# A change to a kernel

A Trainium2 kernel in Tile. Each change is traced through the code before it is run; then its result is given, and at the end why.

## The inputs

From the reference program:

~~~python
D_MODEL = 2048
BATCH = 1
SEQ = 256
DEPTH = 2
N_A = DEPTH // 2
N_B = DEPTH - N_A
M_HEADS = 8
M_QK_DIM = D_MODEL // 2 // M_HEADS
M_V_DIM = D_MODEL // M_HEADS
M_CHUNK = 64
GATE_SOFTCAP = 15.0
M_HQK = M_HEADS * M_QK_DIM
M_HV = M_HEADS * M_V_DIM
M_SPLITS = (M_HQK, 2 * M_HQK, 2 * M_HQK + M_HV, 2 * M_HQK + 2 * M_HV, 2 * M_HQK + 2 * M_HV + M_HEADS)
M_IN_COLS = 2 * M_HQK + 2 * M_HV + 2 * M_HEADS
A_HEADS = 8
A_QK_DIM = D_MODEL // (2 * A_HEADS)
A_V_DIM = 2 * A_QK_DIM
A_HQK = A_HEADS * 2 * A_QK_DIM
A_HV = A_HEADS * A_V_DIM
ROPE_DIM = A_QK_DIM // 4
ROPE_THETA = 500000.0
Q_BLOCK = 128
D_FF = ((8 * D_MODEL // 3 + 255) // 256) * 256
CONV_W = 3
EPS = 1e-6
kernel_name = "yoco_mlstm_diffattn_convffn"
_drawn_inputs = setup_inputs
def setup_inputs(seed: int = 0) -> dict:
    key = jax.random.key(seed)
    ks = jax.random.split(key, 32)
    f32 = jnp.float32
    nrm = lambda k, shape, scale: jax.random.normal(k, shape, f32) * scale
    gain = lambda k, shape: 1.0 + 0.05 * jax.random.normal(k, shape, f32)
    x = jax.random.normal(ks[0], (BATCH, SEQ, D_MODEL), f32)
    offset = jax.random.randint(ks[1], (BATCH, 1), 0, 4096, dtype=jnp.int32)
    positions = offset + jnp.arange(SEQ, dtype=jnp.int32)[None, :]
    fbias = jnp.linspace(3.0, 6.0, M_HEADS, dtype=f32)[None, :] + 0.1 * jax.random.normal(ks[5], (N_A, M_HEADS), f32)
    return {
        "x": x,
        "positions": positions,
        "a_norm": gain(ks[2], (N_A, D_MODEL)),
        "m_w_in": nrm(ks[3], (N_A, D_MODEL, M_IN_COLS), D_MODEL ** -0.5),
        "m_b_igate": nrm(ks[4], (N_A, M_HEADS), 0.1),
        "m_b_fgate": fbias,
        "m_w_hnorm": gain(ks[6], (N_A, M_HEADS, M_V_DIM)),
        "m_w_out": nrm(ks[7], (N_A, M_HV, D_MODEL), M_HV ** -0.5),
        "kv_norm": gain(ks[8], (D_MODEL,)),
        "w_kv": nrm(ks[9], (D_MODEL, A_HQK + A_HV), D_MODEL ** -0.5),
        "b_norm": gain(ks[10], (N_B, D_MODEL)),
        "w_q": nrm(ks[11], (N_B, D_MODEL, A_HQK), D_MODEL ** -0.5),
        "lam_q1": nrm(ks[12], (N_B, A_QK_DIM), 0.1),
        "lam_k1": nrm(ks[13], (N_B, A_QK_DIM), 0.1),
        "lam_q2": nrm(ks[14], (N_B, A_QK_DIM), 0.1),
        "lam_k2": nrm(ks[15], (N_B, A_QK_DIM), 0.1),
        "subln": gain(ks[16], (N_B, A_V_DIM)),
        "w_o": nrm(ks[17], (N_B, A_HV, D_MODEL), A_HV ** -0.5),
        "f_norm": gain(ks[18], (DEPTH, D_MODEL)),
        "w_up": nrm(ks[19], (DEPTH, D_MODEL, 2 * D_FF), D_MODEL ** -0.5),
        "conv_w": nrm(ks[20], (DEPTH, CONV_W, 2 * D_FF), CONV_W ** -0.5),
        "conv_b": nrm(ks[21], (DEPTH, 2 * D_FF), 0.01),
        "w_down": nrm(ks[22], (DEPTH, D_FF, D_MODEL), D_FF ** -0.5),
        "final_norm": gain(ks[23], (D_MODEL,)),
    }
def setup_inputs(seed=0):
    import zlib
    import numpy as np
    out = dict(_drawn_inputs(seed))
    spreads = {}
    factors = {'m_b_igate': 64.0, 'conv_b': 5.132}
    for name, (base, spread) in spreads.items():
        noise = np.random.default_rng([zlib.crc32(name.encode()), seed]).standard_normal(out[name].shape)
        drawn = base * np.exp(spread * noise) if base else spread * noise
        out[name] = __import__('jax').numpy.asarray(drawn.astype(out[name].dtype))
    for name, factor in factors.items():
        out[name] = (out[name] * factor).astype(out[name].dtype)
    return out
~~~

## The kernel

This version passes the check below. Parts that the changes do not touch are left out, as marked.

~~~python
import heapq
import math
from contextlib import ExitStack, contextmanager
import concourse.bass as bass
import concourse.tile as tile
from concourse import mybir
from concourse.masks import make_identity
from concourse._compat import with_exitstack
F32 = mybir.dt.float32
F32R = mybir.dt.float32r
BF16 = mybir.dt.bfloat16
I32 = mybir.dt.int32
AF = mybir.ActivationFunctionType
ALU = mybir.AluOpType
AX = mybir.AxisListType
PSUM = bass.MemoryType.PSUM
P = 128
D = 2048
T = 256
KD = D // P
HEADS = 8
QK = 128
VD = 256
HQK = HEADS * QK
HV = HEADS * VD
AQK = 2 * HEADS * QK
D_FF = 5632
FT = D_FF // P
CAP = 15.0
EPS = 1e-6
SCALE = QK ** -0.5
LAMBDA_INIT = 0.8 - 0.6 * math.exp(-0.3)
NEG = -1e30
G = 512
NG = D // G
RAW = 4
MIXED = (8, 16)
HL = 5
WARM, WARM_X = 28, 24
X_AT = (0, 2, 3, 5, 6, 8, 9)
SQ_AT = (6, 8, 10, 12)
CW = 256
WCOLS = 2048
INV_FREQ = [
    1.0, 0.44036659598350525, 0.1939227432012558, 0.08539710193872452,
    0.03760603070259094, 0.016560440883040428, 0.007292664609849453, 0.0032114461064338684,
    0.0014142135623842478, 0.0006227724370546639, 0.00027424818836152554, 0.00012076973507646471,
    5.3182957344688475e-05, 2.34199997066753e-05, 1.0313385246263351e-05, 4.541670477919979e-06,
]
def two_pi_parts(times):
    left, parts = 2.0 * math.pi * times, []
    for _ in range(2):
        unit = 2.0 ** (math.floor(math.log2(left)) - 10)
        parts.append(math.floor(left / unit) * unit)
        left -= parts[-1]
    return parts + [left]
@with_exitstack
def trunk(
    ctx: ExitStack,
    tc: tile.TileContext,
    freq, x, positions, a_norm, m_w_in, m_b_igate, m_b_fgate, m_w_hnorm, m_w_out,
    kv_norm, w_kv, b_norm, w_q, lam_q1, lam_k1, lam_q2, lam_k2, subln, w_o,
    f_norm, w_up, conv_w, conv_b, w_down, final_norm, out,
):
    nc = tc.nc
    act, dve, pool, pe = nc.scalar, nc.vector, nc.gpsimd, nc.tensor
    const = ctx.enter_context(tc.tile_pool(name="const", bufs=1))
    resid = ctx.enter_context(tc.tile_pool(name="resid", bufs=1))
    big = ctx.enter_context(tc.tile_pool(name="big", bufs=47))
    wpool = ctx.enter_context(tc.tile_pool(name="wpool", bufs=3))
    work = ctx.enter_context(tc.tile_pool(name="work", bufs=2))
    acc_ps = ctx.enter_context(tc.tile_pool(name="acc_ps", bufs=4, space=PSUM))
    sm_ps = ctx.enter_context(tc.tile_pool(name="sm_ps", bufs=4, space=PSUM))
    def block(dt, name, width=T):
        b = big.tile([P, 2 * T + 4], dt, tag="block", name=name)
        return b[:, :width], b[:, width:2 * width], b[:, :2 * width]
    def tmp(name, rows=P, dt=F32):
        return work.tile([rows, T], dt, tag="tmp", name=name, bufs=10)
    def small_ps(name):
        return sm_ps.tile([P, 512], F32, tag="sm", name=name)
    @contextmanager
    def as_written():
        traced = nc.cur_bb.bb.instructions
        before = {i.name for i in traced}
        yield
        last = {}
        for i in traced:
            if i.engine in (act.engine, dve.engine, pe.engine):
                if i.name not in before and i.engine in last:
                    tc.add_manual_dep(i, last[i.engine], mybir.DependencyInfo(mybir.DependencyClass.NoSync, mybir.DependencyReason.DATA), reason="as_written")
                last[i.engine] = i.name
    waiting, clock, loads = [], [0, 0], []
    def later(granules, fn):
        clock[1] += 1
        heapq.heappush(waiting, (clock[0] + granules, clock[1], fn))
    def tick():
        clock[0] += 1
        while waiting and waiting[0][0] <= clock[0]:
            heapq.heappop(waiting)[2]()
    warm, warm_ps = const.tile([P, P], BF16, name="warm"), small_ps("warm_ps")
    dve.memset(warm, 1.0)
    def keep_warm(n):
        for _ in range(n):
            done = pe.matmul(warm_ps[:, :P], warm, warm, start=True, stop=True)
        return done
    keep_warm(WARM)
    tc.keep_in_program_order(act.activation(work.tile([P, 1], F32, name="ahead", bufs=2), warm[:, 0:1], AF.Identity))
    ident = const.tile([P, P], F32, name="ident")
    make_identity(nc, ident)
    ident_r = const.tile([P, P], F32R, name="ident_r")
    dve.tensor_copy(ident_r, ident)
    both_r = const.tile([P, HEADS], F32R, name="both_r")
    dve.tensor_tensor(both_r, ident[:, :HEADS], ident[:, 32:32 + HEADS], op=ALU.add)
    ident_b = const.tile([P, P], BF16, name="ident_b")
    make_identity(nc, ident_b)
    ones = const.tile([P, P], F32, name="ones")
    pool.memset(ones, 1.0)
    half_pi = const.tile([P, 1], F32, name="half_pi")
    pool.memset(half_pi, math.pi / 2)
    mask_a = const.tile([P, 2 * P], BF16, name="mask_a")
    mask_s = const.tile([P, 2 * P], BF16, name="mask_s")
    for m, sign in ((mask_a, 1), (mask_s, -1)):
        pool.memset(m, 0.0)
        m = m.rearrange("p (a c) -> p a c", a=2)
        pool.affine_select(out=m, in_=m, pattern=[[0, 2], [-sign, P]], compare_op=ALU.is_ge, fill=NEG, base=0, channel_multiplier=sign)
    def rows_of(ap):
        return ap.rearrange("(r c) -> r c", c=P)
    def columns(sources, name, dma=None):
        n = sum(s.shape[0] for s in sources)
        cols = const.tile([P, n], F32, name=name)
        at = 0
        for s in sources:
            for r0 in range(0, s.shape[0], P):
                r = min(P, s.shape[0] - r0)
                rows = work.tile([P, P], F32, tag="rows", name="rows")
                (dma or nc.sync).dma_start(rows[:r], s[r0:r0 + r])
                ps = small_ps("cols_ps")
                pe.transpose(ps[:, :r], rows[:r, :], ident[:r, :r])
                dve.tensor_copy(cols[:, at:at + r], ps[:, :r])
                at += r
        return cols
    gain_a = columns([rows_of(a_norm[0])], "gain_a", nc.scalar)
    gate_b = const.tile([40, 1], F32, name="gate_b")
    pool.memset(gate_b, 0.0)
    half_h = const.tile([P, KD], F32, name="half_h")
    sub_g = const.tile([P, 2], F32, name="sub_g")
    ones_row = const.tile([40, T], F32, name="ones_row")
    pool.memset(ones_row, 1.0)
    G_KV, G_B, G_F0, G_F1, G_OUT, G_H, G_SUB, G_LAM = 0, 16, 32, 48, 64, 80, 96, 98
    gains = const.tile([P, 102], F32, name="gains")
    rows = const.tile([P, P], F32, name="rows")
    def parameters_in():
        with tc.issue_after(loads[-1].ins):
            parameter_loads()
    def parameter_loads():
        at = 0
        for a in (rows_of(kv_norm), rows_of(b_norm[0]), rows_of(f_norm[0]), rows_of(f_norm[1]), rows_of(final_norm),
                  rows_of(m_w_hnorm[0].rearrange("h v -> (h v)")), rows_of(subln[0]), lam_q1, lam_k1, lam_q2, lam_k2):
            nc.sync.dma_start(rows[at:at + a.shape[0]], a)
            at += a.shape[0]
    def gate_biases_in():
        with tc.issue_after(loads[-1].ins):
            nc.sync.dma_start(gate_b[0:8], m_b_igate.rearrange("o h -> h o"))
            nc.sync.dma_start(gate_b[32:40], m_b_fgate.rearrange("o h -> h o"))
    def parameters():
        ps = small_ps("cols_ps")
        pe.transpose(ps[:, :102], rows[:102, :], ident[:102, :102])
        dve.tensor_copy(gains, ps[:, :102])
        dve.tensor_scalar(half_h, gains[:, G_H:G_H + KD], 0.5, None, op0=ALU.mult)
        dve.tensor_scalar(sub_g, gains[:, G_SUB:G_SUB + 2], 1.0 - LAMBDA_INIT, None, op0=ALU.mult)
    stream = resid.tile([P, 2, D], F32, name="stream")
    class Norm:
        def __init__(self, gain_cols, name):
            self.cols, self.name = gain_cols, name
            self.r = self.rt = None
            self.kept = {}
            self.sets = [[None] * KD for _ in gain_cols]
            self.parts = work.tile([P, 2, NG], F32, tag="parts", name=f"parts_{name}")
        def squares(self, g):
            for t in range(2):
                act.activation(tmp("sq").bitcast(BF16), stream[:, t, g * G:(g + 1) * G], AF.Square, accum_out=self.parts[:, t, g:g + 1])
        def operands(self, i):
            ps = small_ps("turn_ps")
            for c in range(2):
                for t in range(2):
                    pe.transpose(ps[:, c * T + t * P:c * T + (t + 1) * P], stream[:, t, (i + c) * P:(i + c + 1) * P], ident)
            self.scaled(0, i, ps)
            if len(self.cols) > 1:
                self.kept[i] = block(F32, f"kept{i}")[2]
                act.activation(self.kept[i], ps, AF.Copy)
        def scaled(self, n, i, turned):
            cols, at = self.cols[n]
            for c in range(2):
                self.sets[n][i + c] = scaled_split(turned[:, c * T:(c + 1) * T], cols[:, at + i + c:at + i + c + 1], f"x_{self.name}_{i + c}")
        def second(self, i):
            self.scaled(1, i, self.kept.pop(i))
        def add(self, g):
            self.squares(g)
            for i in range(2):
                later(1, lambda i=i: self.operands(4 * g + 2 * i))
        def rstd(self, after=1):
            with tc.high_priority():
                v = work.tile([P, 2], F32, tag="v2", name="v2")
                dve.tensor_reduce(v, self.parts, axis=AX.X, op=ALU.add)
                dve.tensor_scalar(v, v, 1.0 / D, EPS, op0=ALU.mult, op1=ALU.add)
                self.rt = rsqrt(v, "rt", dve)
            later(after, self.spread)
        def spread(self):
            with tc.high_priority():
                ps = spread(self.rt)
                self.r = work.tile([P, T], F32, tag="rstd", name=f"rstd_{self.name}")
                dve.tensor_copy(self.r, ps[:, :T])
    def rsqrt(v, name, eng):
        i = work.tile([P, 2], I32, tag="rs_i", name="rs_i")
        u = work.tile([P, 2], F32, tag="rs_u", name="rs_u")
        y = work.tile([P, 2], F32, tag=name, name=name, bufs=3)
        dve.tensor_scalar(i, v.bitcast(I32), 1, None, op0=ALU.logical_shift_right)
        dve.tensor_scalar(y.bitcast(I32), i, -1.0, float(0x5F3759DF), op0=ALU.mult, op1=ALU.add)
        for _ in range(3):
            if eng is dve:
                eng.tensor_tensor(u, y, y, op=ALU.mult)
                eng.scalar_tensor_tensor(u, u, -0.5, v, op0=ALU.mult, op1=ALU.mult)
# ... lines 223 to 227 left out
            eng.tensor_tensor(y, y, u, op=ALU.mult)
        return y
    def spread(y):
        h = work.tile([P, 2], F32R, tag="sp_h", name="sp_h")
        l = work.tile([P, 2], F32R, tag="sp_l", name="sp_l")
        dve.tensor_copy(h, y)
        dve.tensor_tensor(l, y, h.bitcast(F32), op=ALU.subtract)
        ps = small_ps("spread_ps")
        for t in range(2):
            cs = slice(t * P, (t + 1) * P)
            pe.matmul(ps[:, cs], h[:, t:t + 1].broadcast_to([P, P]), ident_r, start=True, stop=False)
            pe.matmul(ps[:, cs], l[:, t:t + 1].broadcast_to([P, P]), ident_r, start=False, stop=True)
        return ps
    def split(value, name):
        h, l, hl = block(F32R, name)
        act.activation(h, value, AF.Copy)
        dve.tensor_tensor(l, value, h.bitcast(F32), op=ALU.subtract)
        return h, l, hl
    def scaled_split(ps, scale, name, width=T):
        h, l, hl = block(F32R, name, width)
        act.activation(h[:, :T], ps, AF.Identity, scale=scale)
        dve.scalar_tensor_tensor(l[:, :T], ps, scale, h[:, :T].bitcast(F32), op0=ALU.mult, op1=ALU.subtract)
        return h, l, hl
    spare = {}
    def split_weights(p, h_at, name):
        h, l, _ = block(F32R, f"{name}{h_at}")
        if h_at % 2 == 0:
            spare[name] = block(F32R, f"{name}{h_at}_2")
        hl = spare[name][h_at % 2]
        parts = ((h, l, slice(0, T)), (hl[:, :P], hl[:, P:], slice(T, T + P)))
        for a, _, cs in parts:
            act.activation(a, p[:, cs], AF.Copy)
        for a, b, cs in parts:
            dve.tensor_tensor(b, p[:, cs], a.bitcast(F32), op=ALU.subtract)
        return (h[:, :P], l[:, :P]), (h[:, P:], l[:, P:]), (hl[:, :P], hl[:, P:])
    def weighted(v, p):
        banks = []
        for t in range(2):
            ps = small_ps("val_ps")
            for s in range(t + 1):
                ph, pl = p[t + s]
                vh, vl, _ = v[s]
                for o, (a, b) in enumerate(((ph, vh), (ph, vl), (pl, vh))):
                    pe.matmul(ps[:, :vh.shape[1]], a, b, start=(s == 0 and o == 0), stop=(s == t and o == 2))
            banks.append(ps[:, :vh.shape[1]])
        return banks
    def squares(banks):
        m = work.tile([P, 2], F32, tag="ms", name="ms", bufs=3)
        for t, ps in enumerate(banks):
            act.activation(tmp("sq"), ps[:, :T], AF.Square, accum_out=m[:, t:t + 1])
        return m
    def normed_rows(banks, y, rows):
        for t, ps in enumerate(banks):
            act.activation(rows[t], ps[:, :T], AF.Identity, scale=y[:, t:t + 1])
        return rows
    def turn(rows, name):
        ps = small_ps(name)
        for n in range(2):
            for t in range(2):
                at = n * T + t * P
                pe.transpose(ps[:, at:at + P], rows[t][:, n * P:(n + 1) * P], ident)
        return ps
    def granule(w, c0, cw, k0, kn, raws, j, own=True):
        kc, hc = WCOLS // cw, WCOLS // cw // 2
        at, hc = k0 % kc, min(hc, kn - k0)
        if at == 0:
            raws[j] = wpool.tile([P, kc, cw], F32, tag="raw", name="raw", bufs=RAW)
            n = min(kc, kn - k0)
            loads.append(nc.sync.dma_start(raws[j][:, :n], w[k0 * P:(k0 + n) * P, c0:c0 + cw].rearrange("(k p) n -> p k n", p=P)))
        part = raws[j][:, at:at + hc]
        if not own:
            pairs = [block(F32R, "w2")[:2] for _ in range(hc)]
            for i, (h, l) in enumerate(pairs):
                act.activation(h, part[:, i], AF.Copy)
                dve.tensor_tensor(l, part[:, i], h.bitcast(F32), op=ALU.subtract)
            return pairs
        w2 = wpool.tile([P, WCOLS // cw // 2, 2, cw], F32R, tag="w2", name="w2", bufs=HL)
        act.activation(w2[:, :hc, 0], part, AF.Copy)
        dve.tensor_tensor(w2[:, :hc, 1], part, w2[:, :hc, 0].bitcast(F32), op=ALU.subtract)
        return [(w2[:, i, 0], w2[:, i, 1]) for i in range(hc)]
    def in_order(kn, hc, groups, lead, held=1):
        starts, groups = list(range(0, kn, hc)), list(groups)
        order = [(j, k) for j in groups[:lead] for k in starts[:-held]] + [(j, k) for j in groups[:lead] for k in starts[-held:]]
        return order + [(j, k) for j in groups[lead:] for k in starts], starts[-1]
    def gemm(xs, w, col0, pairs, evac, lead=1, narrow=()):
        kn = len(xs)
        order, last = in_order(kn, 4, pairs, lead)
        raws, accs = {}, {}
        for j, k0 in order:
            if k0 == 0:
                accs[j] = [acc_ps.tile([P, 2 * T], F32, tag="acc", name="acc") for _ in range(2)]
            ps = accs[j]
            halves = granule(w, col0 + j * CW, CW, k0, kn, raws, j)
            wide = j not in narrow
            for i, (wh, wl) in enumerate(halves):
                k = k0 + i
                xh, xl, xhl = xs[k]
                for n in range(2):
# ... lines 326 to 331 left out
                    for o, (a, b, to) in enumerate(ops):
                        pe.matmul(to, a, b, start=(k == 0 and o == 0), stop=(k == kn - 1 and o == len(ops) - 1))
            if k0 == last:
                done = accs.pop(j)
                if wide:
                    for p in done:
                        low = tmp("low")
                        act.activation(low, p[:, T:], AF.Copy)
                        dve.tensor_tensor(p[:, :T], p[:, :T], low, op=ALU.add)
                evac(j, [p[:, :T] for p in done])
            tick()
    def gemm_tokens(xs, w, col0, groups, evac, cw=G, lead=1):
        kn, hc = len(xs), WCOLS // cw // 2
        order, last = in_order(kn, hc, groups, lead, held=4 // hc)
        raws, accs = {}, {}
        for j, k0 in order:
            if k0 == 0:
                accs[j] = [acc_ps.tile([P, 2 * T], F32, tag="acc", name="acc")[:, :cw] for _ in range(2)]
            ps = accs[j]
            for i, (wh, wl) in enumerate(granule(w, col0 + j * cw, cw, k0, kn, raws, j)):
                k = k0 + i
                xh, xl, _ = xs[k]
                for t in range(2):
                    s = slice(t * P, (t + 1) * P)
                    for o, (a, b) in enumerate(((xh, wh), (xl, wh), (xh, wl))):
                        pe.matmul(ps[t], a[:, s], b, start=(k == 0 and o == 0), stop=(k == kn - 1 and o == 2))
            if k0 == last:
                evac(j, accs.pop(j))
            tick()
    def sevenths(w, c0, k0, j, raws):
        raw = wpool.tile([P, 4, G], F32, tag="raw", name="raw", bufs=RAW)
        loads.append(nc.sync.dma_start(raw, w[k0 * P:(k0 + 4) * P, c0:c0 + G].rearrange("(k p) n -> p k n", p=P)))
        b = raw.rearrange("p (a k) (c n) -> p a (k c) n", a=2, c=2)
        d = wpool.tile([P, 2, 4, T], F32, tag="raw", name="diff", bufs=RAW)
        dve.tensor_tensor(d[:, :, 0:2], b[:, :, 0:1].broadcast_to([P, 2, 2, T]), b[:, :, 1:3], op=ALU.subtract)
        dve.tensor_tensor(d[:, :, 2], b[:, :, 2], d[:, :, 0], op=ALU.subtract)
        dve.tensor_tensor(d[:, :, 3], b[:, :, 3], d[:, :, 2], op=ALU.subtract)
        pairs = []
        for a in range(2):
            out = []
            for src in (b[:, a, 1:4], d[:, a]):
                n = src.shape[1]
                w2 = wpool.tile([P, 4, 2, T], F32R, tag="w2", name="w2", bufs=HL)
                act.activation(w2[:, :n, 0], src, AF.Copy)
                dve.tensor_tensor(w2[:, :n, 1], src, w2[:, :n, 0].bitcast(F32), op=ALU.subtract)
                out += [(w2[:, i, 0], w2[:, i, 1]) for i in range(n)]
            pairs.append(out)
        return pairs
    def gemm_sevenths(xs, mixed, w, groups, evac, at):
        kn, raws = len(xs), {}
        last = max(mixed)
        for g in groups:
            a, b = (acc_ps.tile([P, 2 * T], F32, tag="acc", name="acc") for _ in range(2))
            c = d = None
            k0 = 0
            while k0 < kn:
                if k0 in at:
                    if c is None:
                        c, d = small_ps("mix"), small_ps("mix")
                    parts = sevenths(w, g * G, k0, g, raws)
                    for p, (b1, b2, b3, t1, t3, t2, t4) in enumerate(parts):
                        k = k0 + 2 * p
                        first, end = c is not None and k == at[0], k == at[-1] + 2
                        (x0h, x0l, _), (x1h, x1l, _) = xs[k], xs[k + 1]
                        s1, s2, s3, s4 = mixed[k]
                        lo, hi = slice(0, P), slice(P, T)
                        c0, c1 = slice(0, T), slice(T, 2 * T)
                        ops = (((x0h[:, lo], x0l[:, lo]), b1, c[:, c0], first),
                               ((x1h[:, lo], x1l[:, lo]), b3, a[:, c1], False),
                               (s4, b2, a[:, c0], False),
                               (s1, t1, d[:, c0], first),
                               (s3, t3, d[:, c1], False),
                               (s2, t2, c[:, c1], False),
                               ((x1h[:, hi], x1l[:, hi]), t4, b[:, c1], False))
                        for (sh, sl), (th, tl), to, start in ops:
                            for o, (u, v) in enumerate(((sh, th), (sl, th), (sh, tl))):
                                pe.matmul(to, u, v, start=start and o == 0, stop=end and o == 2 and to is not a and to is not b, skip_group_check=True)
                        if p == 0:
                            tick()
                    k0 += 4
                else:
                    for i, (wh, wl) in enumerate(granule(w, g * G, G, k0, kn, raws, g)):
                        xh, xl, _ = xs[k0 + i]
                        for t, ps in enumerate((a, b)):
                            s = slice(t * P, (t + 1) * P)
                            for o, (u, v) in enumerate(((xh, wh), (xl, wh), (xh, wl))):
                                pe.matmul(ps, u[:, s], v, start=(k0 + i == 0 and o == 0), stop=(k0 + i == kn - 1 and o == 2), skip_group_check=True)
                    k0 += 2
                tick()
            evac(g, (a, b), (c, d))
    def gemm_by_tokens(xs, w, col0, evac):
        kn, raws, halves = len(xs), {}, []
        ps = [acc_ps.tile([P, 2 * T], F32, tag="acc", name="acc")[:, :T] for _ in range(2)]
        for t in range(2):
            s = slice(t * P, (t + 1) * P)
            for k in range(kn):
                if t == 0 and k % 4 == 0:
                    halves += granule(w, col0, CW, k, kn, raws, 0, own=k < HL * 4)
                xh, xl, _ = xs[k]
                wh, wl = halves[k]
                for o, (a, b) in enumerate(((xh, wh), (xl, wh), (xh, wl))):
                    pe.matmul(ps[t], a[:, s], b, start=(k == 0 and o == 0), stop=(k == kn - 1 and o == 2))
                if k % 4 == 3 or k == kn - 1:
                    if k == kn - 1:
                        evac(t, ps[t])
                    tick()
    def mixed_in(g, mix):
        c, d = mix
        c0, c1 = slice(g * G, g * G + T), slice(g * G + T, (g + 1) * G)
        u = block(F32, "mixed")
        act.activation(u[0], c[:, T:], AF.Copy)
        dve.tensor_tensor(u[0], c[:, :T], u[0], op=ALU.add)
        dve.tensor_tensor(u[1], d[:, T:], u[0], op=ALU.add)
        dve.tensor_tensor(stream[:, 0, c1], c[:, :T], stream[:, 0, c1], op=ALU.add)
        dve.tensor_tensor(stream[:, 0, c0], stream[:, 0, c0], u[0], op=ALU.add)
        both = stream[:, 1, g * G:(g + 1) * G].rearrange("p (c n) -> p c n", c=2)
        dve.tensor_tensor(both, both, u[1].rearrange("p (o n) -> p o n", o=1).broadcast_to([P, 2, T]), op=ALU.add)
        dve.tensor_tensor(stream[:, :, c0], d[:, :T].rearrange("p (o n) -> p o n", o=1).broadcast_to([P, 2, T]), stream[:, :, c0], op=ALU.add)
    def residual(norm):
        def evac(g, ps, mix=None):
            if mix is not None:
                mixed_in(g, mix)
            for t in range(2):
                rows = stream[:, t, g * G:(g + 1) * G]
                dve.tensor_tensor(rows, ps[t], rows, op=ALU.add)
            if norm is not None:
                norm.add(g)
        return evac
    norm_a = Norm([(gain_a, 0)], "a")
    def first_product(evac):
        xs, w = norm_a.sets[0], m_w_in[0]
        n = HQK // P
        banks = [acc_ps.tile([P, 2 * T], F32, tag="acc", name="acc") for _ in range(n // 2)]
        ps = [banks[j // 2][:, j % 2 * T:(j % 2 + 1) * T] for j in range(n)]
        raw = {}
        def x_in(k):
            nc.sync.dma_start(stream[:, :, k * P:(k + 2) * P], x[0, :, k * P:(k + 2) * P].rearrange("(t p) c -> p t c", p=P))
        def w_in(k, kc, cols=slice(0, HQK)):
            loads.append(nc.sync.dma_start(raw[k][:, k % 2:k % 2 + kc, cols], w[k * P:(k + kc) * P, cols].rearrange("(k p) n -> p k n", p=P)))
        def loads_in(k):
            if k % 2 == 0:
                raw[k] = raw[k + 1] = wpool.tile([P, 2, HQK], F32, tag="raw", name="raw", bufs=RAW)
            if k == 0:
                for c in halves:
                    w_in(k, 1, c)
            elif k < 4:
                w_in(k, 1)
            elif k % 2 == 0:
                w_in(k, 2)
            if k in X_AT:
                x_in(2 + 2 * X_AT.index(k))
        def w_split(k):
            w2[k] = wpool.tile([P, 2, HQK], F32R, tag="w2", name="w2", bufs=HL)
            part = raw[k][:, k % 2]
            for c in (halves if k < 2 else (slice(0, HQK),)):
                act.activation(w2[k][:, 0, c], part[:, c], AF.Copy)
                dve.tensor_tensor(w2[k][:, 1, c], part[:, c], w2[k][:, 0, c].bitcast(F32), op=ALU.subtract)
        def products(k):
            xh, xl, _ = xs[k]
            for j in range(n):
                s = slice(j * P, (j + 1) * P)
                for o, (a, b) in enumerate(((w2[k][:, 0, s], xh), (w2[k][:, 0, s], xl), (w2[k][:, 1, s], xh))):
                    pe.matmul(ps[j], a, b, start=(k == 0 and o == 0 and j % 2 == 0), stop=(k == KD - 1 and o == 2), skip_group_check=True)
        halves, w2 = (slice(0, 512), slice(512, HQK)), {}
        x_in(0)
        for k in range(4):
# ... lines 498 to 519 left out
    def mlstm(norm):
# ... lines 521 to 523 left out
        rows = {}
        def gates():
            gw = wpool.tile([P, WCOLS], F32, tag="raw", name="gw", bufs=RAW)[:, :KD * 16].rearrange("p (k n) -> p k n", n=16)
            gate_w = wpool.tile([P, KD, 104], F32R, tag="w2", name="gate_w", bufs=HL)
            pool.memset(gate_w.bitcast(F32), 0.0)
            nc.sync.dma_start(gw, w[:, 2 * HQK + 2 * HV:].rearrange("(k p) n -> p k n", p=P))
            for a, b in ((0, 0), (8, 32)):
                act.activation(gate_w[:, :, b:b + 8], gw[:, :, a:a + 8], AF.Copy)
                dve.tensor_tensor(gate_w[:, :, 64 + b:72 + b], gw[:, :, a:a + 8], gate_w[:, :, b:b + 8].bitcast(F32), op=ALU.subtract)
            gps = small_ps("gps")
            for k in range(KD):
                pe.matmul(gps[:104], gate_w[:, k], xs[k][2], start=(k == 0), stop=(k == KD - 1))
            (z, e), (s, s2), (lf, c_row), (mx, m_row) = (block(F32, f"gate_{n}")[:2] for n in range(4))
            z, e, s, s2, lf = (a[:40] for a in (z, e, s, s2, lf))
            act.activation(e, gps[:40, T:], AF.Copy)
            act.activation(s, gps[64:104, :T], AF.Copy)
            dve.tensor_tensor(z, gps[:40, :T], e, op=ALU.add)
            dve.tensor_tensor(z, z, s, op=ALU.add)
            dve.tensor_tensor(z, z, norm.r[:40], op=ALU.mult)
            dve.tensor_scalar(z, z, gate_b, 1.0 / CAP, op0=ALU.add, op1=ALU.mult)
            act.activation(z, z, AF.Tanh)
            dve.tensor_scalar(z, z, CAP, None, op0=ALU.mult)
            act.activation(e[f], z[f], AF.Abs)
            act.activation(e[f], e[f], AF.Exp, scale=-1.0)
            dve.tensor_scalar(s[f], e[f], 2.0, None, op0=ALU.add)
            dve.reciprocal(s2[f], s[f])
            dve.tensor_tensor(s[f], e[f], s2[f], op=ALU.mult)
            dve.tensor_tensor(s2[f], s[f], s[f], op=ALU.mult)
            terms = [1.0 / (2 * n + 1) for n in range(9)]
            dve.tensor_scalar(lf[f], s2[f], terms[8], None, op0=ALU.mult)
            for n in range(7, 0, -1):
                dve.scalar_tensor_tensor(lf[f], lf[f], terms[n], s2[f], op0=ALU.add, op1=ALU.mult)
            dve.scalar_tensor_tensor(lf[f], lf[f], 1.0, s[f], op0=ALU.add, op1=ALU.mult)
            dve.tensor_scalar(e[f], z[f], 0.0, None, op0=ALU.min)
            dve.scalar_tensor_tensor(lf[f], lf[f], -2.0, e[f], op0=ALU.mult, op1=ALU.add)
            dve.tensor_tensor_scan(s[f], ones_row[f], lf[f], 0.0, op0=ALU.mult, op1=ALU.add)
            later(5, lambda: running_max(z, s, c_row[:8], mx[:8], m_row[:8]))
        def running_max(z, b, c_row, mx, m_row):
            b_ps = small_ps("b_ps")
            pe.matmul(b_ps[:8, :T], ident[f, 32:40], b[f], start=True, stop=True)
            dve.tensor_tensor(c_row, z[:8], b_ps[:8, :T], op=ALU.subtract)
            dve.tensor_tensor_scan(mx, c_row, c_row, 0.0, op0=ALU.max, op1=ALU.max)
            dve.tensor_tensor(m_row, mx, b_ps[:8, :T], op=ALU.add)
            nm = block(F32R, "nm")[0]
            pool.memset(nm.bitcast(F32), 0.0)
            dve.tensor_scalar(nm[:8], mx, -1.0, None, op0=ALU.mult)
            dve.scalar_tensor_tensor(nm[32:40], mx, -1.0, nm[:8].bitcast(F32), op0=ALU.mult, op1=ALU.subtract)
            rows["nm"] = nm
            later(1, lambda: columns_of(c_row, m_row))
        def columns_of(c_row, m_row):
            ct_ps = small_ps("ct_ps")
            for i, row in enumerate((c_row, m_row)):
                for t in range(2):
                    at = 16 * i + 8 * t
                    pe.transpose(ct_ps[:, at:at + 8], row[:, t * P:(t + 1) * P], ident[:8, :8])
            c_col = work.tile([P, 16], F32, name="c_col", bufs=1)
            e2m = work.tile([P, 2, 8], F32, name="e2m", bufs=1)
            dve.tensor_copy(c_col, ct_ps[:, :16])
            act.activation(e2m, ct_ps[:, 16:32].rearrange("p (t h) -> p t h", t=2), AF.Exp, scale=-2.0)
            rows["c"], rows["e2m"] = c_col, e2m
        q, k, v, hn = ([None] * HEADS for _ in range(4))
        outs = [None] * KD
        def evac_q(ps):
            for j in range(HEADS):
                if j % 2 == 0:
                    q[j:j + 2] = block(F32, f"mq{j // 2}")[:2]
                dve.scalar_tensor_tensor(q[j], ps[j], SCALE, norm.r, op0=ALU.mult, op1=ALU.mult)
        def evac_k(j, ps):
            k[2 * j:2 * j + 2] = block(F32, f"mk{j}")[:2]
            for n in range(2):
                dve.tensor_tensor(k[2 * j + n], ps[n], norm.r, op=ALU.mult)
        def evac_v(g, ps):
            for c in range(2):
                h = 2 * g + c
                v[h] = [scaled_split(ps[t][:, c * VD:(c + 1) * VD], norm.rt[:, t:t + 1], f"mv{h}_{t}", T + 2) for t in range(2)]
                for vh, vl, _ in v[h]:
                    pool.memset(vh[:, T:].bitcast(F32), 1.0)
                    pool.memset(vl[:, T:].bitcast(F32), 0.0)
                later(1 + 4 * c, lambda h=h: weights(h))
        def weights(h):
            wt = block(F32, "wt")[2][:, :384]
            w_ps = small_ps("w_ps")[:, :T]
            pe.matmul(w_ps, both_r[:, h:h + 1].broadcast_to([P, P]), rows["nm"], start=True, stop=True)
            diagonal = wt.rearrange("p (a c) -> p a c", c=P)[:, 0:3:2]
            dve.tensor_tensor(diagonal, w_ps.rearrange("p (a c) -> p a c", a=2), mask_s.rearrange("p (a c) -> p a c", a=2), op=ALU.add)
# ... lines 609 to 618 left out
        def values(h, p):
            banks = weighted(v[h], p)
            m = squares(banks)
            d = work.tile([P, 2], F32, tag="den", name="den", bufs=3)
            for t in range(2):
                dve.tensor_copy(d[:, t:t + 1], banks[t][:, T:T + 1])
            dve.tensor_tensor(d, d, d, op=ALU.mult)
            dve.tensor_tensor(d, d, rows["e2m"][:, :, h], op=ALU.max)
            pool.tensor_scalar(d, d, EPS * VD, None, op0=ALU.mult)
            pool.tensor_tensor(d, d, m, op=ALU.add)
            pool.tensor_scalar(d, d, 1.0 / VD, 1e30, op0=ALU.mult, op1=ALU.min)
            y = rsqrt(d, "yh", pool)
            later(2, lambda: scaled(h, banks, y))
        def scaled(h, banks, y):
            hn[h] = normed_rows(banks, y, block(F32, f"hn{h}")[:2])
        def evac_o(g, ps):
            for c in range(2):
                h, rows = 2 * g + c, []
                for t in range(2):
                    o = tmp("o")
                    act.activation(o, ps[t][:, c * VD:(c + 1) * VD], AF.Tanh, scale=rt_half[:, t:t + 1])
                    dve.scalar_tensor_tensor(o, o, 1.0, hn[h][t], op0=ALU.add, op1=ALU.mult)
                    rows.append(o)
                later(1, lambda h=h, rows=rows: turned(h, rows))
        def turned(h, rows):
            ps = turn(rows, "hn_ps")
            for n in range(2):
                i = 2 * h + n
                outs[i] = scaled_split(ps[:, n * T:(n + 1) * T], half_h[:, i:i + 1], f"mo{i}")
        rt_half = work.tile([P, 2], F32, name="rt_half", bufs=1)
# ... lines 649 to 656 left out
        gemm_tokens(xs, w, 2 * HQK + HV, range(4), evac_o)
        return outs
    def conv_ffn(layer, norm, evac_down, finish=None):
        cw = convs[layer]
        later(2, norm.rstd)
        half = FT // 2
        for part in range(2):
            hidden = [None] * half
            conv_of = {}
            def conv(ps, f):
                u = tmp("u")
                dve.tensor_tensor(u, ps, norm.r, op=ALU.mult)
                c = tmp("c")
                act.activation(c, u, AF.Identity, bias=cw[:, 3, f:f + 1], scale=cw[:, 2, f:f + 1])
                dve.scalar_tensor_tensor(c[:, 1:], u[:, :T - 1], cw[:, 1, f:f + 1], c[:, 1:], op0=ALU.mult, op1=ALU.add)
                dve.scalar_tensor_tensor(c[:, 2:], u[:, :T - 2], cw[:, 0, f:f + 1], c[:, 2:], op0=ALU.mult, op1=ALU.add)
                return c
            def evac_gate(j, ps):
                for n in range(2):
                    c = conv(ps[n], part * half + 2 * j + n)
                    act.activation(c, c, AF.Silu)
                    conv_of[2 * j + n] = c
            mixed = {}
            def evac_val(j, ps):
                pair = []
                for n in range(2):
                    f = 2 * j + n
                    c = conv(ps[n], FT + part * half + f)
                    dve.tensor_tensor(c, c, conv_of[f], op=ALU.mult)
                    hidden[f] = split(c, f"hid{f}")
                    pair.append(c)
                if 4 * (j // 2) in MIXED:
                    mixed[2 * j] = mix(pair)
            def mix(pair):
                (a11, a21), (a12, a22) = ((c[:, :P], c[:, P:]) for c in pair)
                s = block(F32, "sum")[2].rearrange("p (a n) -> p a n", a=4)
                dve.tensor_tensor(s[:, 0], a21, a22, op=ALU.add)
                dve.tensor_tensor(s[:, 1], s[:, 0], a11, op=ALU.subtract)
                dve.tensor_tensor(s[:, 2], a21, a11, op=ALU.subtract)
                dve.tensor_tensor(s[:, 3], a12, s[:, 1], op=ALU.subtract)
                h, l = (block(F32R, "mix")[2].rearrange("p (a n) -> p a n", a=4) for _ in range(2))
                act.activation(h, s, AF.Copy)
                dve.tensor_tensor(l, s, h.bitcast(F32), op=ALU.subtract)
                return [(h[:, i], l[:, i]) for i in range(4)]
# ... lines 701 to 711 left out
    def rotary_tables():
        pos_i = tmp("pos_i", 32, I32)
        nc.sync.dma_start(pos_i, positions.broadcast_to([32, T]))
        fr = const.tile([32, 2], F32, name="fr")
# ... lines 716 to 728 left out
        sin_t = const.tile([32, T], F32, name="sin_t")
        cos_t = const.tile([32, T], F32, name="cos_t")
# ... lines 731 to 735 left out
    def lambda_col():
        pr = const.tile([P, 2], F32, name="pr")
# ... lines 738 to 742 left out
        ex = const.tile([P, 2], F32, name="ex")
        act.activation(ex, ps[:, :2], AF.Exp)
        neg = const.tile([P, 1], F32, name="neg_lam")
# ... lines 746 to 748 left out
    def attention(norm):
# ... lines 750 to 755 left out
            def evac(j, ps):
                pair = block(F32, f"{name}{j}")
                for n in range(2):
                    r = pair[n]
                    dve.tensor_tensor(r, ps[n], norm.r, op=ALU.mult)
                    sw = tmp("sw", 32)
                    dve.stream_shuffle(sw, r[:32], swap)
                    pool.tensor_tensor(sw, sw, sin_t, op=ALU.mult)
                    dve.tensor_tensor(r[:32], r[:32], cos_t, op=ALU.mult)
                    dve.tensor_tensor(r[:32], r[:32], sw, op=ALU.add)
                    dst[2 * j + n] = r
                if then is not None:
                    later(3, lambda: then(j))
            return evac
        def softmax(h):
            nmax = work.tile([P, 4], F32, tag="nmax", name="nmax")
            l = work.tile([P, 4], F32, tag="l", name="l")
# ... lines 773 to 793 left out
        def turned(h, p):
            t_ps = small_ps("t_ps")
            for d, s in ((0, 2), (1, 0), (2, 1)):
                pe.transpose(t_ps[:, d * P:(d + 1) * P], p[:, s * P:(s + 1) * P], ident)
            pt[h] = split_weights(t_ps, h, "pt")
        def evac_v(g, ps):
            for c in range(2):
                h = 2 * g + c
                v = [scaled_split(ps[t][:, c * VD:(c + 1) * VD], norm.rt[:, t:t + 1], f"av{h}_{t}") for t in range(2)]
                later(3 + (4 if g < 3 else 1) * c, lambda h=h, v=v: values(h, v))
        def values(h, v):
            banks = weighted(v, pt[h])
            m = squares(banks)
            pool.tensor_scalar(m, m, 1.0 / VD, EPS, op0=ALU.mult, op1=ALU.add)
            y = rsqrt(m, "yh", pool)
            later(2, lambda: scaled(h, banks, y))
        def scaled(h, banks, y):
            normal = normed_rows(banks, y, [tmp("nrm") for _ in range(2)])
            later(1, lambda: placed(h, normal))
        def placed(h, normal):
            ps = turn(normal, "an_ps")
            for n in range(2):
                outs[2 * h + n] = scaled_split(ps[:, n * T:(n + 1) * T], sub_g[:, n:n + 1], f"ao{2 * h + n}")
        later(2, norm.rstd)
        evac_q = rotated(q, "aq")
        def evac_q_and_operands(j, ps):
            evac_q(j, ps)
            norm.second(2 * j)
# ... lines 822 to 842 left out
    end = work.tile([P, 5, 2], F32, name="end", bufs=1)
    gain_rows, keep = [], {}
    W0, W1 = (NG - 1) * G, D - T
    def gain_cols(c0, width):
        return gain_rows[c0 // G][2][:, c0 % G:c0 % G + width]
    def evac_last(g, ps, mix=None):
        if mix is not None:
            mixed_in(g, mix)
        if g == 0:
            tc.keep_in_program_order(act.activation(work.tile([P, 1], F32, name="ahead", bufs=2), ones[:, 0:1], AF.Sqrt))
# ... lines 853 to 855 left out
        c0, width = g * G, G
# ... lines 857 to 865 left out
    def sums_but_last():
        for t in range(2):
            dve.tensor_reduce(end[:, 1, t:t + 1], norm_out.parts[:, t], axis=AX.X, op=ALU.add)
        dve.tensor_scalar(end[:, 0], end[:, 1], 0.25 / D, 0.25 * EPS, op0=ALU.mult, op1=ALU.add)
    def tokens_done(t, ps):
        base, total, quarter, half, r = (end[:, i, t:t + 1] for i in range(5))
        rows = stream[:, t, W1:]
# ... lines 873 to 880 left out
        dve.scalar_tensor_tensor(rows, rows, r, gain_cols(W1, T), op0=ALU.mult, op1=ALU.mult)
        for eng, c0, c1 in ((act, 0, 768), (dve, 768, W1)):
# ... lines 883 to 886 left out
        for c0, c1 in ((0, 768), (768, D)):
            nc.sync.dma_start(out[0, t * P:(t + 1) * P, c0:c1], stream[:, t, c0:c1])
    def finish(hidden, rows):
        gemm_tokens(hidden, rows[:, W0:], 0, [0], lambda j, ps: evac_last(NG - 1, ps), cw=T)
        gemm_by_tokens(hidden, rows, W1, tokens_done)
    conv_ffn(1, norm_f1, evac_last, finish=finish)
_INS = ['x', 'positions', 'a_norm', 'm_w_in', 'm_b_igate', 'm_b_fgate', 'm_w_hnorm', 'm_w_out',
        'kv_norm', 'w_kv', 'b_norm', 'w_q', 'lam_q1', 'lam_k1', 'lam_q2', 'lam_k2', 'subln', 'w_o',
        'f_norm', 'w_up', 'conv_w', 'conv_b', 'w_down', 'final_norm']
_OUTS = [((1, 256, 2048), 'float32')]
def kernel(**inputs):
# ... lines 898 to 905 left out
    for name, a in [('freq', freq)] + [(n, inputs[n]) for n in _INS]:
        a = _np.ascontiguousarray(a)
        arrays[f"in_{name}_dram"] = a
        args.append(nc.dram_tensor(f"in_{name}_dram", a.shape, _mybir.dt.from_np(a.dtype), kind="ExternalInput").ap())
    for i, (shape, dtype) in enumerate(_OUTS):
        dt = _mybir.dt.from_np(_np.dtype(dtype))
        args.append(nc.dram_tensor(f"out_{i}_dram", shape, dt, kind="ExternalOutput").ap())
# ... lines 913 to 918 left out
~~~

## The check

Each version is built for the chip and then run in the instruction-level simulator with its race detector on. The run must end, and the outputs must be finite and agree with the reference within bounds. A version can fail by a data race, a semaphore race, a deadlock, NaN or inf, wrong values, a read of memory that it has not written, or a refusal by the build. The simulator fills memory that was never written with NaN and refuses most reads of bytes that still belong to an earlier tile. Tile gives a tile its slot at its first write; tiles of one tag take their slots in the order in which the code first writes them, while other ready work may be reordered; a deadlock over slots is found when the kernel is built.

## Change 1, to the kernel above

~~~diff
--- before.py
+++ after.py
@@ -34,7 +34,7 @@
 G = 512
 NG = D // G
 RAW = 4
-MIXED = (8, 16)
+MIXED = (4, 12, 20)
 HL = 5
 WARM, WARM_X = 28, 24
 X_AT = (0, 2, 3, 5, 6, 8, 9)
@@ -66,7 +66,7 @@
     act, dve, pool, pe = nc.scalar, nc.vector, nc.gpsimd, nc.tensor
     const = ctx.enter_context(tc.tile_pool(name="const", bufs=1))
     resid = ctx.enter_context(tc.tile_pool(name="resid", bufs=1))
-    big = ctx.enter_context(tc.tile_pool(name="big", bufs=47))
+    big = ctx.enter_context(tc.tile_pool(name="big", bufs=49))
     wpool = ctx.enter_context(tc.tile_pool(name="wpool", bufs=3))
     work = ctx.enter_context(tc.tile_pool(name="work", bufs=2))
     acc_ps = ctx.enter_context(tc.tile_pool(name="acc_ps", bufs=4, space=PSUM))
@@ -75,7 +75,7 @@
         b = big.tile([P, 2 * T + 4], dt, tag="block", name=name)
         return b[:, :width], b[:, width:2 * width], b[:, :2 * width]
     def tmp(name, rows=P, dt=F32):
-        return work.tile([rows, T], dt, tag="tmp", name=name, bufs=10)
+        return work.tile([rows, T], dt, tag="tmp", name=name, bufs=8)
     def small_ps(name):
         return sm_ps.tile([P, 512], F32, tag="sm", name=name)
     @contextmanager
@@ -132,7 +132,7 @@
         for s in sources:
             for r0 in range(0, s.shape[0], P):
                 r = min(P, s.shape[0] - r0)
-                rows = work.tile([P, P], F32, tag="rows", name="rows")
+                rows = work.tile([P, P], F32, tag="rows", name="rows", bufs=1)
                 (dma or nc.sync).dma_start(rows[:r], s[r0:r0 + r])
                 ps = small_ps("cols_ps")
                 pe.transpose(ps[:, :r], rows[:r, :], ident[:r, :r])
@@ -144,11 +144,9 @@
     pool.memset(gate_b, 0.0)
     half_h = const.tile([P, KD], F32, name="half_h")
     sub_g = const.tile([P, 2], F32, name="sub_g")
-    ones_row = const.tile([40, T], F32, name="ones_row")
-    pool.memset(ones_row, 1.0)
     G_KV, G_B, G_F0, G_F1, G_OUT, G_H, G_SUB, G_LAM = 0, 16, 32, 48, 64, 80, 96, 98
     gains = const.tile([P, 102], F32, name="gains")
-    rows = const.tile([P, P], F32, name="rows")
+    rows = block(F32, "rows")[0][:, :P]
     def parameters_in():
         with tc.issue_after(loads[-1].ins):
             parameter_loads()
@@ -358,28 +356,27 @@
             if k0 == last:
                 evac(j, accs.pop(j))
             tick()
-    def sevenths(w, c0, k0, j, raws):
-        raw = wpool.tile([P, 4, G], F32, tag="raw", name="raw", bufs=RAW)
-        loads.append(nc.sync.dma_start(raw, w[k0 * P:(k0 + 4) * P, c0:c0 + G].rearrange("(k p) n -> p k n", p=P)))
-        b = raw.rearrange("p (a k) (c n) -> p a (k c) n", a=2, c=2)
-        d = wpool.tile([P, 2, 4, T], F32, tag="raw", name="diff", bufs=RAW)
-        dve.tensor_tensor(d[:, :, 0:2], b[:, :, 0:1].broadcast_to([P, 2, 2, T]), b[:, :, 1:3], op=ALU.subtract)
+    def sevenths(w, c0, k0, n):
+        raw = wpool.tile([P, 4, G], F32, tag="raw", name="raw", bufs=RAW)[:, :2 * n]
+        loads.append(nc.sync.dma_start(raw, w[k0 * P:(k0 + 2 * n) * P, c0:c0 + G].rearrange("(k p) n -> p k n", p=P)))
+        b = raw.rearrange("p (a k) (c n) -> p a (k c) n", a=n, c=2)
+        d = wpool.tile([P, 2, 4, T], F32, tag="raw", name="diff", bufs=RAW)[:, :n]
+        dve.tensor_tensor(d[:, :, 0:2], b[:, :, 0:1].broadcast_to([P, n, 2, T]), b[:, :, 1:3], op=ALU.subtract)
         dve.tensor_tensor(d[:, :, 2], b[:, :, 2], d[:, :, 0], op=ALU.subtract)
         dve.tensor_tensor(d[:, :, 3], b[:, :, 3], d[:, :, 2], op=ALU.subtract)
         pairs = []
-        for a in range(2):
+        for a in range(n):
             out = []
             for src in (b[:, a, 1:4], d[:, a]):
-                n = src.shape[1]
+                m = src.shape[1]
                 w2 = wpool.tile([P, 4, 2, T], F32R, tag="w2", name="w2", bufs=HL)
-                act.activation(w2[:, :n, 0], src, AF.Copy)
-                dve.tensor_tensor(w2[:, :n, 1], src, w2[:, :n, 0].bitcast(F32), op=ALU.subtract)
-                out += [(w2[:, i, 0], w2[:, i, 1]) for i in range(n)]
+                act.activation(w2[:, :m, 0], src, AF.Copy)
+                dve.tensor_tensor(w2[:, :m, 1], src, w2[:, :m, 0].bitcast(F32), op=ALU.subtract)
+                out += [(w2[:, i, 0], w2[:, i, 1]) for i in range(m)]
             pairs.append(out)
         return pairs
     def gemm_sevenths(xs, mixed, w, groups, evac, at):
         kn, raws = len(xs), {}
-        last = max(mixed)
         for g in groups:
             a, b = (acc_ps.tile([P, 2 * T], F32, tag="acc", name="acc") for _ in range(2))
             c = d = None
@@ -388,10 +385,10 @@
                 if k0 in at:
                     if c is None:
                         c, d = small_ps("mix"), small_ps("mix")
-                    parts = sevenths(w, g * G, k0, g, raws)
+                    parts = sevenths(w, g * G, k0, min(2, (kn - k0) // 2))
                     for p, (b1, b2, b3, t1, t3, t2, t4) in enumerate(parts):
                         k = k0 + 2 * p
-                        first, end = c is not None and k == at[0], k == at[-1] + 2
+                        first, end = k == at[0], k0 == at[-1] and p == len(parts) - 1
                         (x0h, x0l, _), (x1h, x1l, _) = xs[k], xs[k + 1]
                         s1, s2, s3, s4 = mixed[k]
                         lo, hi = slice(0, P), slice(P, T)
@@ -406,7 +403,7 @@
                         for (sh, sl), (th, tl), to, start in ops:
                             for o, (u, v) in enumerate(((sh, th), (sl, th), (sh, tl))):
                                 pe.matmul(to, u, v, start=start and o == 0, stop=end and o == 2 and to is not a and to is not b, skip_group_check=True)
-                        if p == 0:
+                        if p < len(parts) - 1:
                             tick()
                     k0 += 4
                 else:
@@ -556,7 +553,8 @@
             dve.scalar_tensor_tensor(lf[f], lf[f], 1.0, s[f], op0=ALU.add, op1=ALU.mult)
             dve.tensor_scalar(e[f], z[f], 0.0, None, op0=ALU.min)
             dve.scalar_tensor_tensor(lf[f], lf[f], -2.0, e[f], op0=ALU.mult, op1=ALU.add)
-            dve.tensor_tensor_scan(s[f], ones_row[f], lf[f], 0.0, op0=ALU.mult, op1=ALU.add)
+            dve.memset(e[f], 1.0)
+            dve.tensor_tensor_scan(s[f], e[f], lf[f], 0.0, op0=ALU.mult, op1=ALU.add)
             later(5, lambda: running_max(z, s, c_row[:8], mx[:8], m_row[:8]))
         def running_max(z, b, c_row, mx, m_row):
             b_ps = small_ps("b_ps")
~~~

### Trace

1. The diff, in order.
- `MIXED` goes from (8, 16) to (4, 12, 20): it selects which hidden chunks get `mix` blocks and presumably the `at` of `gemm_sevenths`.
- `big` bufs go from 47 to 49 (tag "block").
- Tag "tmp" goes from 10 to 8 slots.
- Tag "rows" in `columns` goes from 2 slots to 1.
- `ones_row` is removed, and outer `rows` moves from `const` into a "block" tile.
- `sevenths` takes `n` pairs and slices raw and diff. `gemm_sevenths` changes `n`, `first`, `end` and the tick condition, and drops an unused `last`.
- `gates` writes `e[f]` with 1.0 and feeds it to the scan.

2. Do the mixed operands exist under the indices read? `half = FT // 2` is 22, so `j` runs 0 to 10. `if 4 * (j // 2) in MIXED` holds for j = 2, 3 (value 4), 6, 7 (value 12) and 10 (value 20). That fills mixed[4], [6], [12], [14], [20]. With kn = 22, the readers use k = k0 + 2p: 4, 6; 12, 14; and at k0 = 20, `min(2, (kn - k0) // 2)` is 1, so only 20. The sets agree, and `xs[21]` is the last read. The call that passes `at` is in left-out lines, so equality of `at` with `MIXED` is not shown.

3. Walk one group. `granule` with cw = 512 has kc = 4 and hc = 2.
- k0 = 0: 0 % 4 is 0, so a raw is loaded with four chunks. k0 = 2 uses its second half.
- k0 = 4: `sevenths`, two pairs.
- k0 = 8: 8 % 4 is 0, a new raw. k0 = 10 follows.
- k0 = 12: `sevenths`. k0 = 16, 18: a granule pair, loaded at 16.
- k0 = 20: `sevenths` with n = 1, then k0 becomes 24 and the loop ends.

Every `granule` entry after a `sevenths` starts on a multiple of 4, so `raws[j]` is never stale. Chunks 0 to 21 are each covered once.

4. Shapes at n = 1. `raw[:, :2]` is [P, 2, 512]. `"p (a k) (c n) -> p a (k c) n"` with a = 1, c = 2 gives k = 2. The step of k is 512 and of c is 256, so (k c) merges into 4 blocks of 256. The load writes both chunks, rows 20·128 to 22·128. `d` is [P, 1, 4, T]; broadcast [P, 1, 2, T] against `b[:, :, 1:3]` matches, and all four d blocks are written before `d[:, a]` is copied. `m` is 3 and 4, and only those w2 entries are returned. Renaming the inner `n` to `m` matters, since `n` is now the loop bound. No unwritten byte is read.

5. PSUM flags. `first = k == at[0]` is true at k = 4, p = 0. Into `c`, the first product has start on columns 0:T; the s2·t2 product then goes to T:2T without start. The Trainium skill's PSUM page says such a start clears the bits of the whole bank, so the second half overwrites at first touch. Bank `d` behaves alike: s1·t1 starts it before s3·t3. Banks `a` and `b` are started by chunk 0 in `granule`, before k = 4, so their sevenths products accumulate. All sums of c and d continue to k = 20.

6. Does the missing final granule leave `b` without a stop? `stop=(k0 + i == kn - 1 ...)` never fires, since chunk 21 is now in `sevenths`. There `to is not a` compares a slice with the tile and is always true, so `end` gives stops to a[:, c0], a[:, c1], b[:, c1] and both halves of c and d. b[:, 0:T] gets its last product at chunk 19 with no stop, and `evac` reads it. The PSUM page states that last_mm has no observable effect and that a synchronised read of a partial sum is allowed; the data are complete, Tile orders the read, and `skip_group_check=True` is on these calls. Values are right. A check on an open group is the residue here.

7. Does the "block" pool hold? Up to j = 10 of part 0: 16 xs, 22 hidden, 8 earlier mix blocks, then sum, h, l: 49 exactly. During that part's down product: 16 + 22 + 10 + `u` in `mixed_in` = 49 again. The old peak was 16 + 22 + 8 + 1 = 47. Both fit with none spare.

Part 1 of layer 0 also fills a following norm. If that has two gains, each group writes 4 xs and 2 kept. Group 2's operands fire at the first tick of group 3, after chunks 0 and 1 are used for the last time: 20 + 10 + 18 = 48. The last `u` comes when hidden blocks have been consumed. The growth of the peak never exceeds the two added slots.

8. The `rows` block. Its slot is taken at its first write in `parameter_loads`; the eleven loads fill 5·16 + 16 + 2 + 4 = 102 rows, and `parameters` transposes `rows[:102, :]`. Width 128 of 256 is the part written. After that the slot is free. `half_h` is used in the mLSTM's `turned`, so `parameters` comes before either conv FFN and the block does not share the peak of step 7. The mLSTM phase has two more slots against one more tenant. The `rows` in `mlstm` is a separate local dict.

9. Gates. `e[f]` is last read by `scalar_tensor_tensor(lf[f], lf[f], -2.0, e[f], ...)`; the memset follows on the same engine and Tile tracks the write after read and the scan's read after write. The scan multiplies state by 1.0 and adds `lf`, as before. `e[f]` and `lf[f]` have the same partitions; by `ident[f, 32:40]` and `gate_b[32:40]`, f is the rows 32:40, one quadrant. `running_max` gets z, s and others, not e. Closed.

10. "tmp" at 8 slots. `conv` holds u and c; `evac_val` holds two conv_of and a pair: 2 + c + u + c is at most 5, plus a `low`. Even with two pairs of gates pending, 4 + c + u + c is 7. `evac_o` holds 4 rows until the next tick, and attention holds 2 per head. The order of gates and values, and `rotary_tables`, are in left-out lines.

11. "rows" with one slot: each load waits for the preceding transpose and copy chain's transpose, whose own load is earlier. No cycle follows from program order.

12. Bank use of "sm": c and d are now held from k0 = 4, not 8. The operand turns fire at the tick after k0 = 0, before c and d; later `spread` needs one more. Four slots suffice. Ticks per group stay 11: old 4+2+2+2+1, new 2+2+2+2+2+1.

13. Space. Growth is 2·2064 = 4128 bytes. Freed: 2048 (tmp), 512 (rows slot), 1024 (`ones_row`), 512 (const rows): 4096. Net is +32, or +64 if a block rounds up to 2080. The visible large items are 49·2064 = 101136, raw 32768, w2 40960, stream 16384, tmp 8192: 199440 bytes, against about 212992 usable. The small pools are partly left out, so the total cannot be formed; the growth is tiny.

14. Weighing. No definite fault was found. The riskiest new access is the read of b after chunks 20 and 21, closed by `min(2, (kn - k0) // 2)` with mixed[20] and by the new `end`. The remaining risks are the exact 49 slots, tmp use in unseen lines, and the space margin. The forecast is that the version passes.

Verdict before the run: it passes the check (chance of passing: 80 in 100).

### Result

The version passed the check. It also gave the right result on a Trainium2 chip.

## Why change 1 passed

A near version deadlocked:

~~~text
DeadlockException: Deadlock detected!
Tile mix_6075 (needed by I-6077, InstActivation from kernel.py::697) is waiting for a slot of tag 'block' of pool 'big' (bufs=47); all of that tag's slots are held by hid0_3921, hid10_4989, hid11_4999, hid12_5199, hid13_5209, hid14_5418, hid15_5428, hid16_5637, hid17_5647, hid18_5847, hid19_5857, hid1_3931, hid20_6057, hid21_6067, hid2_4131, hid3_4141, hid4_4341, hid5_4351, hid6_4560, hid7_4570, hid8_4779, hid9_4789, mix_4359, mix_4360, mix_4578, mix_4579, mix_5217, mix_5218, mix_5436, mix_5437, sum_6070, x_f0_0_3127, x_f0_10_3454, x_f0_11_3457, x_f0_12_3678, x_f0_13_3681, x_f0_14_3689, x_f0_1 [cut]
[cut]
~~~

From that version to this one (the hunks that bear on the fault; 6 others are left out):

~~~diff
--- before.py
+++ after.py
@@ -67,5 +67,5 @@
     const = ctx.enter_context(tc.tile_pool(name="const", bufs=1))
     resid = ctx.enter_context(tc.tile_pool(name="resid", bufs=1))
-    big = ctx.enter_context(tc.tile_pool(name="big", bufs=47))
+    big = ctx.enter_context(tc.tile_pool(name="big", bufs=49))
     wpool = ctx.enter_context(tc.tile_pool(name="wpool", bufs=3))
     work = ctx.enter_context(tc.tile_pool(name="work", bufs=2))
~~~

The tightest place is the last `mix` of part 0. `if 4 * (j // 2) in MIXED` with (4, 12, 20) fires at j = 2, 3, 6, 7 and 10. At j = 10, 16 operand blocks of `x_f0`, which part 1 still needs, 22 `hid` blocks and 8 earlier `mix` blocks are live. That is 46, and `mix` then writes `s`, `h` and `l`. `l` reads both `s` and `h`, so all three are held together: 49. The down product meets 49 again: 16 + 22 + 10 plus `u` in `mixed_in`. `tc.tile_pool(name="big", bufs=49)` covers both exactly.

The near version kept 47. Its message lists 22 `hid`, 8 `mix` and `sum_6070`; the remaining 16 of the 47 must be `x_f0` operands, though that end of the list is cut. `mix_6075`, whose writer is an InstActivation, is therefore `h`, the 48th block; `l` would have been the 49th. A pool of 48 was not run, but by this count it would stop at `l`.

The deciding rule comes from the code's lifetimes and the message: a new tile needs a free slot of its tag.

The trace in hindsight. The forecast was right. Step 7 decided it: its "16 xs, 22 hidden, 8 earlier mix blocks, then sum, h, l: 49 exactly" agrees with the near version's message, and its old peak of 47 and its second count of 49 also recount correctly. One remark in step 4 is false: renaming the inner `n` to `m` does not matter for the result, because `for a in range(n)` takes its bound once, when the loop starts, and no later line of `sevenths` reads the pair count. The result settles the doubt left in step 6, the space margin left open in step 13 (+32 or +64 bytes), and the tmp count of step 10. Steps 2, 8, 9 and 10 lean on left-out lines: the call that passes `at`, the place where `parameters` is called, the value of `f`, and the order of gates and values. The chip run gave the right result as well.

To carry over. When a change adds entries to a list that selects which intermediates are kept, recount the live tiles of the shared tag at the last entry, including every temporary that must coexist inside the helper, and compare that with `bufs`.
